# A change to a kernel

A Trainium2 kernel in Tile. Each change is traced through the code before it is run; then its result is given, and at the end why.

## The inputs

From the reference program:

~~~python
D_MODEL = 1024
BATCH = 1
SEQ = 512
DEPTH = 1
HEAD_DIM = 64
GDN_HEADS = 6
GDN_CONV = 4
GDN_CHUNK = 64
GDN_WIDTH = GDN_HEADS * HEAD_DIM
NSA_HEADS = 6
NSA_KV_HEADS = 2
NSA_GROUP = NSA_HEADS // NSA_KV_HEADS
NSA_WIDTH = NSA_HEADS * HEAD_DIM
NSA_KV_WIDTH = NSA_KV_HEADS * HEAD_DIM
CMP_LEN = 32
CMP_STRIDE = 16
CMP_HIDDEN = 256
SEL_BLOCK = 64
SEL_TOPK = 16
WINDOW = 512
Q_BLOCK = 128
FORCED_SCORE = 1e4
POOL_WINDOWS = (2, 4, 8, 16)
POOL_GROUP_DIM = 64
POOL_WIDTH = 4 * POOL_GROUP_DIM
D_MIX = GDN_WIDTH + NSA_WIDTH + POOL_WIDTH
IN_SPLITS = (3 * GDN_WIDTH, GDN_WIDTH, GDN_HEADS, GDN_HEADS, NSA_WIDTH, 6 * NSA_KV_WIDTH, 3 * NSA_HEADS, POOL_WIDTH)
D_IN = 3 * GDN_WIDTH + GDN_WIDTH + GDN_HEADS + GDN_HEADS + NSA_WIDTH + 6 * NSA_KV_WIDTH + 3 * NSA_HEADS + POOL_WIDTH
D_FF = 4 * D_MODEL
EPS = 1e-6
kernel_name = "hymba_gdn_nsa_pool_hybrid"
_drawn_inputs = setup_inputs
def setup_inputs(seed: int = 0) -> dict:
    key = jax.random.key(seed)
    keys = jax.random.split(key, 20)
    nrm = lambda k, shape, s: jax.random.normal(k, shape, jnp.float32) * s
    L = DEPTH
    x = nrm(keys[0], (BATCH, SEQ, D_MODEL), 1.0)
    norm_mix = 1.0 + nrm(keys[1], (L, D_MODEL), 0.02)
    w_in = nrm(keys[2], (L, D_MODEL, D_IN), D_MODEL ** -0.5)
    conv_w = nrm(keys[3], (L, GDN_CONV, 3 * GDN_WIDTH), GDN_CONV ** -0.5)
    a_log = jnp.log(jax.random.uniform(keys[4], (L, GDN_HEADS), jnp.float32, 1.0, 16.0))
    dt = jnp.exp(jax.random.uniform(keys[5], (L, GDN_HEADS), jnp.float32, math.log(1e-3), math.log(1e-1)))
    dt_bias = dt + jnp.log(-jnp.expm1(-dt))
    gdn_norm = 1.0 + nrm(keys[6], (L, HEAD_DIM), 0.02)
    nsa_q_norm = 1.0 + nrm(keys[7], (L, HEAD_DIM), 0.02)
    nsa_k_norm = 1.0 + nrm(keys[8], (L, 3, HEAD_DIM), 0.02)
    cmp_pos = nrm(keys[9], (L, 2, CMP_LEN, HEAD_DIM), 0.1)
    cmp_w1 = nrm(keys[10], (L, 2, CMP_LEN * HEAD_DIM, CMP_HIDDEN), (CMP_LEN * HEAD_DIM) ** -0.5)
    cmp_w2 = nrm(keys[11], (L, 2, CMP_HIDDEN, HEAD_DIM), CMP_HIDDEN ** -0.5)
    pool_w = nrm(keys[12], (L, len(POOL_WINDOWS), POOL_GROUP_DIM, POOL_GROUP_DIM), POOL_GROUP_DIM ** -0.5)
    pool_scale = 1.0 + nrm(keys[13], (L, POOL_WIDTH), 0.1)
    w_out = nrm(keys[14], (L, D_MIX, D_MODEL), (2 * DEPTH * D_MIX) ** -0.5)
    norm_ffn = 1.0 + nrm(keys[15], (L, D_MODEL), 0.02)
    w_ffn1 = nrm(keys[16], (L, D_MODEL, D_FF), D_MODEL ** -0.5)
    w_ffn2 = nrm(keys[17], (L, D_FF, D_MODEL), (2 * DEPTH * D_FF) ** -0.5)
    return {"x": x, "norm_mix": norm_mix, "w_in": w_in, "conv_w": conv_w, "a_log": a_log, "dt_bias": dt_bias,
            "gdn_norm": gdn_norm, "nsa_q_norm": nsa_q_norm, "nsa_k_norm": nsa_k_norm, "cmp_pos": cmp_pos,
            "cmp_w1": cmp_w1, "cmp_w2": cmp_w2, "pool_w": pool_w, "pool_scale": pool_scale, "w_out": w_out,
            "norm_ffn": norm_ffn, "w_ffn1": w_ffn1, "w_ffn2": w_ffn2}
def setup_inputs(seed=0):
    import zlib
    import numpy as np
    out = dict(_drawn_inputs(seed))
    spreads = {}
    factors = {'norm_mix': 4.423,
     'gdn_norm': 8.0,
     'nsa_q_norm': 8.0,
     'nsa_k_norm': 8.0,
     'cmp_pos': 11.716,
     'norm_ffn': 12.618,
     'pool_scale': 3.847}
    for name, (base, spread) in spreads.items():
        noise = np.random.default_rng([zlib.crc32(name.encode()), seed]).standard_normal(out[name].shape)
        drawn = base * np.exp(spread * noise) if base else spread * noise
        out[name] = __import__('jax').numpy.asarray(drawn.astype(out[name].dtype))
    for name, factor in factors.items():
        out[name] = (out[name] * factor).astype(out[name].dtype)
    return out
~~~

## The kernel

This version passes the check below. Parts that the changes do not touch are left out, as marked.

~~~python
from contextlib import ExitStack
import concourse.bass as bass
import concourse.tile as tile
from concourse import mybir
from concourse.bass import ts
from concourse.masks import make_identity
from concourse._compat import with_exitstack
F32 = mybir.dt.float32
F32R = mybir.dt.float32r
BF16 = mybir.dt.bfloat16
F16 = mybir.dt.float16
U16 = mybir.dt.uint16
I32 = mybir.dt.int32
AF = mybir.ActivationFunctionType
ALU = mybir.AluOpType
AX = mybir.AxisListType
PSUM = bass.MemoryType.PSUM
P = 128
T = 512
D = 1024
NT = T // P
KC = D // P
DFF = 4096
H = 6
HD = 64
NEG = -1e30
EPS = 1e-6
def f32v(ap):
    return ap.bitcast(F32)
@with_exitstack
def trunk_kernel(ctx, tc, x, norm_mix, w_in, conv_w, a_log, dt_bias, gdn_norm, nsa_q_norm, nsa_k_norm,
                 cmp_pos, cmp_w1, cmp_w2, pool_w, pool_scale, w_out, norm_ffn, w_ffn1, w_ffn2, out):
    nc = tc.nc
    V, S, G, PE, SY = nc.vector, nc.scalar, nc.gpsimd, nc.tensor, nc.sync
    def pool(name, bufs, side="left", space=None, reuse="tile"):
        kw = {} if space is None else {"space": space}
        return tc.tile_pool(name=name, bufs=bufs, side=side, reuse_waits=reuse, **kw)
    cst = ctx.enter_context(pool("cst", 1))
    sml = ctx.enter_context(pool("sml", 2))
    bank = ctx.enter_context(pool("bank", 1, space=PSUM))
    _n = [0]
    def nm(s):
        _n[0] += 1
        return f"{s}{_n[0]}"
    def banks(*ids):
        c = [0]
        def get():
            b_ = ids[c[0] % len(ids)]
            c[0] += 1
            return bank.tile([P, 512], F32, tag=f"b{b_}", name=nm("ps"))
        return get
# ... lines 52 to 55 left out
    def ctile(shape, dt, name):
        return cst.tile(shape, dt, tag=name, name=name)
    r2 = ctx.enter_context(pool("r2", 1))
    N2 = 25
    def t2(shape, name, dt=F32):
        return r2.tile(shape, dt, tag="t", name=nm(name), bufs=N2)
# ... lines 62 to 65 left out
    xin = xes.enter_context(pool("xin", 1, side="right"))
    ident = ctile([P, P], F32, "ident")
    make_identity(nc, ident)
    identb = ctile([P, P], BF16, "identb")
    rcp = ctile([P, 16], F32, "rcp")
    G.iota(rcp, [[1, 16]], base=1, channel_multiplier=0, allow_small_or_imprecise_dtypes=True)
    V.reciprocal(rcp, rcp)
    def bc(ap, name, n, tmp=True):
        t = xin.tile([P, n], F32, tag=name, name=name) if tmp else ctile([P, n], F32, name)
        SY.dma_start(t, ap.partition_broadcast(P))
        return t
    def rsqrt(y, a, n, p=P):
        V.tensor_single_scalar(y.bitcast(I32), a.bitcast(I32), 1, ALU.logical_shift_right)
        V.tensor_scalar(y.bitcast(I32), y.bitcast(I32), -1.0, float(0x5EF759DF - 0x80000000), ALU.mult, ALU.add)
        t = sml.tile([P, n], F32, tag=f"rs{n}", name=nm("rs"))[:p]
        for _ in range(3):
            if n == 1:
                V.scalar_tensor_tensor(t, y, a, y, ALU.mult, ALU.mult)
            else:
                V.tensor_tensor(t, y, y, ALU.mult)
                V.tensor_tensor(t, t, a, ALU.mult)
            V.scalar_tensor_tensor(y, t, -1.5, y, ALU.add, ALU.mult)
    late = []
    def load(parts, pl_=None, tag="", bufs=(1, 1, 4)):
# ... lines 90 to 92 left out
        hi, lo = (pl_.tile([P, nk, n], F32R, tag=t_ + tag, name=nm(t_), bufs=bufs[1]) for t_ in ("hi", "lo"))
        rs = []
        for k in range(0, nk, bufs[2]):
            r = pl_.tile([P, bufs[2], n], F32, tag="raw" + tag, name=nm("raw"), bufs=bufs[0])
            for c0, v in parts:
                late.append(SY.dma_start(r[:, :, c0:c0 + v.shape[-1]],
                                         v[k * P:(k + bufs[2]) * P].rearrange("(k p) n -> p k n", p=P)))
            rs.append((r, slice(k, k + bufs[2])))
        return rs, hi, lo
    def split(rs, hi, lo, e="AG"):
        for r, k in rs:
            {"A": S.copy, "V": V.tensor_copy, "G": G.tensor_copy}[e[0]](hi[:, k], r)
            {"V": V, "G": G}[e[1]].tensor_tensor(lo[:, k], r, f32v(hi[:, k]), ALU.subtract)
        return hi, lo
    def load_half(parts, tag="", bufs=(2, 2, 2), e="AG"):
        return split(*load(parts, tag=tag, bufs=bufs), e)
    def mm3(ps, ah, al, bh, bl, start, stop, **kw):
        PE.matmul(ps, ah, bh, start=start, stop=False, **kw)
        PE.matmul(ps, ah, bl, start=False, stop=False, **kw)
        PE.matmul(ps, al, bh, start=False, stop=stop, **kw)
    def split_rows(dst_h, dst_l, ps):
        S.copy(dst_h, ps)
        V.tensor_tensor(dst_l, ps, f32v(dst_h), ALU.subtract)
    kp = tc.keep_in_program_order
    def norm_sq(i):
        ss = sml.tile([P, 1], F32, tag="ss0", name=nm("ss"))
        sq = xin.tile([P, D], F32, tag="sq", name=nm("sq"))
        kp(S.activation(sq, xw[i], AF.Square, accum_out=ss))
        nr[i] = ss
    def norm_root(i):
        ss = nr[i]
        r, t = (sml.tile([P, 1], F32, tag=t_, name=nm(t_)) for t_ in ("r1", "rs1"))
# ... lines 125 to 135 left out
    def norm_b(i):
        scr = [t2([P, T], "scr") for _ in range(2)]
        for b in range(2):
            kp(V.scalar_tensor_tensor(scr[b], xt[i][b], nr[i][0], gmix[b], ALU.mult, ALU.mult))
        nps[i] = [pg() for _ in range(2)]
        for ps, sc in zip(nps[i], scr):
            for k in range(4):
                t_ = kp(PE.transpose(ps[:, ts(k, P)], sc[:, ts(k, P)], ident))
        return t_
    def norm_c(i):
        for q, ps in enumerate(nps[i]):
            c = slice(4 * q, 4 * q + 4), ts(i, P)
            p3 = ps.rearrange("p (k t) -> p k t", k=4)
            a_ = kp(S.copy(hTh[:, c[0], c[1]], p3))
            v_ = kp(V.tensor_tensor(hTl[:, c[0], c[1]], p3, f32v(hTh[:, c[0], c[1]]), ALU.subtract))
        return a_, v_
    hTh = hTp.tile([P, KC, T], F32R, tag="hTh", name="hTh")
    hTl = hTp.tile([P, KC, T], F32R, tag="hTl", name="hTl")
    win = w_in[0]
    slab_a = ([], [])
    def load_x(i):
        t = xin.tile([P, D], F32, tag=f"x{i}", name=f"x{i}")
        SY.dma_start(t, x[0, ts(i, P), :])
        xw[i] = t
        xt[i] = [t[:, ts(b, T)] for b in range(2)]
    def dma_a(q):
        rows = slice(512 * q, 512 * q + 512)
        return load([(0, win[rows, 1536:1804]), (268, win[rows, 2700:2718])], xin, f"a{q}")
    def hi_a(q):
        rs, hi, lo = ra[q]
        for r, k in rs:
            kp(S.copy(hi[:, k], r))
    def lo_a(q):
        rs, hi, lo = ra[q]
        for r, k in rs:
            kp(V.tensor_tensor(lo[:, k], r, f32v(hi[:, k]), ALU.subtract))
        for k in range(4):
            for c, t_ in enumerate((hi, lo)):
                slab_a[c].append(t_[:, k])
    xt, xw, ra, nr, nps = {}, {}, [], {}, {}
    one1 = xin.tile([1, 1], F32, tag="one1", name="one1")
# ... lines 177 to 179 left out
    grow = xin.tile([1, D], F32, tag="grow", name="grow")
    S.dma_start(grow, norm_mix[0:1, :])
    onep = xin.tile([1, P], F32, tag="onep", name="onep")
    V.memset(onep, 1.0)
    wps = pn()
    gmix = [pp_() for _ in range(2)]
    for n_ in (8, None, 8):
        if n_:
            for _ in range(n_):
                kp(PE.matmul(wps[:, 0:P], ident, ident, start=True, stop=True))
        else:
            for b in range(2):
                kp(PE.matmul(gmix[b], onep, grow[:, ts(b, T)], start=True, stop=True))
    for i in range(2):
        ra.append(dma_a(i))
        load_x(i + 1)
    load_x(3)
    BA = ctile([P, NT, 12], F32, "BA")
    gate = ctile([P, NT, 18], F32, "gate")
    aps = {}
    def proj_a(i, k0, k1):
        if k0 == 0:
            aps[i] = pm()
        ps = aps[i][:, :286]
        for k in range(k0, k1):
            ah, al = hTh[:, k, ts(i, P)], hTl[:, k, ts(i, P)]
            kp(PE.matmul(ps, ah, slab_a[0][k], start=k == 0, stop=False))
            kp(PE.matmul(ps, ah, slab_a[1][k], start=False, stop=False))
            kp(PE.matmul(ps, al, slab_a[0][k], start=False, stop=k == KC - 1))
    def block_mask(name, cond_pattern):
        t = ctile([P, P], F32, name)
        G.memset(t, 1.0)
        step, base, mult = cond_pattern
        G.affine_select(t, t, [[step, P]], ALU.is_ge, 0.0, base=base, channel_multiplier=mult)
        G.memset(t[0:64, 64:128], 0.0)
        G.memset(t[64:128, 0:64], 0.0)
        return t
    G.tensor_copy(identb, ident)
    sgt = block_mask("sgt", (-1, -1, 1))
    sle = block_mask("sle", (1, 0, -1))
    id2 = ctile([P, 64], F32, "id2")
    le64 = ctile([P, 64], F32, "le64")
    lvf = xin.tile([P, 7, 64], F32, tag="lvf", name="lvf")
    lv = ctile([P, 7, 64], U16, "lv")
    id16 = ctile([P, 64], F16, "id16")
    for p in range(2):
        h = slice(64 * p, 64 * p + 64)
        G.tensor_copy(id2[h], ident[h, h])
        G.tensor_copy(le64[h], sle[h, h])
    G.tensor_copy(id16, id2)
# ... lines 230 to 233 left out
    negf = xin.tile([P, P], F32, tag="negf", name="negf")
# ... lines 235 to 242 left out
    ngc = xin.tile([P, NT, 32], F32, tag="ngc", name="ngc")
# ... lines 244 to 250 left out
    G.affine_select(vld, vld, [[0, 1]], ALU.is_ge, 0.0, base=-31, channel_multiplier=1)
# ... lines 252 to 280 left out
    vrow = xin.tile([78, P], F32, tag="vrow", name="vrow")
# ... lines 282 to 286 left out
    ps = pn()
    PE.transpose(ps[:, :78], vrow, ident[:78, :78])
    vT = ctile([P, 78], F32, "vT")
    V.tensor_copy(vT, ps[:, :78])
    cwT = ctile([P, 36], F32, "cwT")
    V.tensor_scalar(cwT, vT[:, 0:36], 0.5, None, ALU.mult)
    qn_b = bc(nsa_q_norm[0], "qn_b", HD)
    kn_b = bc(nsa_k_norm[0].rearrange("a d -> (a d)"), "kn_b", 3 * HD)
# ... lines 295 to 300 left out
    gnh = ctile([P, HD], F32, "gnh")
    V.tensor_scalar(gnh, gn_b, 0.5, None, ALU.mult)
    for m in range(6):
        n = 1 << m
# ... lines 305 to 317 left out
        G.affine_select(v, v, [[2, 32], [0, 1]], ALU.is_ge, 0.0, base=0, channel_multiplier=-1)
    G.tensor_copy(lv, lvf)
    consts.close()
    yTh, yTl = [None] * KC, [None] * KC
    def y_tiles(cs):
        for c in cs:
            yTh[c], yTl[c] = t2([P, T], f"yTh{c}", F32R), t2([P, T], f"yTl{c}", F32R)
# ... lines 325 to 328 left out
    VC = ctile([96, 2, HD], F32, "VC")
    KCT = ctile([P, 2, 64], F32R, "KCT")
    kr = gdp.tile([P, NT, H, HD], F32, tag="kr", name="kr")
    qr = gdp.tile([P, NT, H, HD], F32, tag="qr", name="qr")
    vb = gdp.tile([P, NT, H, HD], F32, tag="vb", name="vb")
    zt = gdp.tile([P, NT, H, HD], F32, tag="zt", name="zt")
    def heads(ap, n):
        return ap.rearrange("p (h d) -> p h d", h=n)
    for i in range(NT):
        ps = aps[i]
# ... lines 339 to 345 left out
    def chunks(parts):
        for q in range(2):
            nsl[0] += 1
            hi, lo = load_half([(c0, v[4 * P * q:4 * P * q + 4 * P]) for c0, v in parts], e="AV")
            yield [(4 * q + k, hi[:, k], lo[:, k]) for k in range(4)]
    def proj_tok(parts, done):
        pss = [pm() for _ in range(2)]
        for ws in chunks(parts):
            for b, ps in enumerate(pss):
                for k, wh, wl in ws:
                    for i in range(2):
                        for n_, (a_, w_) in enumerate(((hTh, wh), (hTh, wl), (hTl, wh))):
                            PE.matmul(ps[:, ts(i, 256)], a_[:, k, ts(2 * b + i, P)], w_,
                                      start=(k == 0 and n_ == 0 and i == 0),
                                      stop=(k == KC - 1 and n_ == 2 and i == 1), skip_group_check=True)
                    yield 0.64
        done([ps.rearrange("p (i n) -> p i n", i=2) for ps in pss])
    def proj_feat(cols, done):
        pss = [pm() for _ in cols]
        for ws in chunks([(P * f, win[:, c:c + P]) for f, c in enumerate(cols)]
                         if len(cols) == 1 or cols[1] != cols[0] + P else [(0, win[:, cols[0]:cols[0] + 2 * P])]):
            for f, ps in enumerate(pss):
                for k, wh, wl in ws:
                    mm3(ps, wh[:, ts(f, P)], wl[:, ts(f, P)], hTh[:, k], hTl[:, k], k == 0, k == KC - 1)
                    yield 0.64
        yield from done(pss)
    Fs = {}
    def windows(pss):
        for a, ps in enumerate(pss):
            for kv in range(2):
                F = t2([P, 528], f"F{a}{kv}")
                G.memset(F[:, 504:528], 0.0)
                src = ps[64 * kv:64 * kv + 64]
                S.copy(F[0:64, 0:512], src)
                S.copy(F[64:128, 0:511], src[:, 1:512])
                Fs[a, kv] = F
        yield 0
    sp = ctile([P, NT, 12], F32, "sp")
    sp_e = ctile([P, NT, 12], F32, "sp_e")
    sp_u = ctile([P, NT, 12], F32, "sp_u")
    V.tensor_scalar(BA[:, :, 0:6], BA[:, :, 0:6], -1.0, None, ALU.mult)
    V.tensor_tensor(BA[:, :, 6:12], BA[:, :, 6:12], dt_b.unsqueeze(1).to_broadcast([P, NT, H]), ALU.add)
    V.scalar_tensor_tensor(sp_e, BA, -1.0, BA, ALU.mult, ALU.min)
    S.activation(sp_e, sp_e, AF.Exp)
    V.tensor_scalar(sp_u, sp_e, 1.0, None, ALU.add)
    S.activation(sp, sp_u, AF.Ln)
    V.tensor_scalar(sp_u, sp_u, -1.0, None, ALU.add)
    V.tensor_tensor(sp_e, sp_e, sp_u, ALU.subtract)
    V.tensor_tensor(sp, sp, sp_e, ALU.add)
    V.scalar_tensor_tensor(sp, BA, 0.0, sp, ALU.max, ALU.add)
    sbt = ctile([P, NT, H], F32, "sbt")
    S.activation(sbt, sp[:, :, 0:6], AF.Exp, scale=-0.5)
# ... lines 398 to 403 left out
    for n_, m_ in enumerate((sle, sgt, blk1)):
        PE.matmul(gsc[:, 24 * n_:24 * n_ + 24], m_, g2, start=True, stop=True)
    egc = ctile([P, 3, NT, H], F32, "egc")
    S.activation(egc.rearrange("p a i h -> p (a i h)"), gsc[:, 0:72], AF.Exp)
    ssk = ctile([P, NT, H], F32, "ssk")
    ssq = ctile([P, NT, H], F32, "ssq")
    def conv(kind, j, ps):
        t0 = {"q": 0, "k": 3, "v": 6}[kind] + j
        acc = t2([P, T], "acc")
        S.activation(acc, ps, AF.Copy, scale=cwT[:, 27 + t0:28 + t0])
# ... lines 414 to 418 left out
        V.scalar_tensor_tensor(acc, th, 1.0, acc, ALU.add, ALU.mult)
        tp = pn()
        for i in range(NT):
            PE.transpose(tp[:, ts(i, P)], acc[:, ts(i, P)], ident)
        t4 = tp.rearrange("p (i h d) -> p i h d", i=NT, h=2)
        hs = slice(2 * j, 2 * j + 2)
        if kind == "v":
# ... lines 426 to 428 left out
        S.copy(dst[:, :, hs, :], t4)
        S.activation(th, tp, AF.Square)
        V.tensor_reduce(ss[:, :, hs], th.rearrange("p (i h d) -> p i h d", i=NT, h=2), AX.X, ALU.add)
    def unit_norm(kind):
        ss, dst = (ssk, kr) if kind == "k" else (ssq, qr)
        V.tensor_scalar(ss, ss, 0.5, 0.5 * EPS, ALU.mult, ALU.add)
        rs = ctile([P, NT, H], F32, f"rs{kind}")
        rsqrt(rs.rearrange("p i h -> p (i h)"), ss.rearrange("p i h -> p (i h)"), 24)
        if kind == "k":
            V.tensor_tensor(rs, rs, sbt, ALU.mult)
        else:
            V.tensor_scalar(rs, rs, 0.125, None, ALU.mult)
        for i in range(NT):
            V.tensor_tensor(dst[:, i], dst[:, i], rs[:, i].unsqueeze(2).to_broadcast([P, H, HD]), ALU.mult)
    def prep_heads(src, kg, qn, dst):
        n = len(dst)
        X = [t2([P, 4, P], "X") for _ in range(NT)]
        for b in range(2):
            scr = t2([P, 2, 4, HD], "qks")
            s_ = scr[:, :, 0:n]
            ss = sml.tile([P, 2, n], F32, tag=f"ssp{n}", name=nm("ss"))
            r = sml.tile([P, 2, n], F32, tag=f"rp{n}", name=nm("r"))
# ... lines 451 to 454 left out
            if qn:
                V.tensor_scalar(r[:, :, 0:qn], r[:, :, 0:qn], 0.125, None, ALU.mult)
            V.tensor_tensor(s_, src[b], r.unsqueeze(3).to_broadcast([P, 2, n, HD]), ALU.mult)
            if qn < n:
# ... lines 459 to 465 left out
        for h, x0 in enumerate(dst):
            ps = pn()
            for i in range(NT):
                PE.transpose(ps[:, ts(i, P)], X[i][:, h, :], ident)
            XT[x0] = t2([P, T], "XT", F32R)
            if h < qn:
# ... lines 472 to 478 left out
    def flatten(a):
        f = [t2([P, 4, P], "fs", F32R) for _ in range(4)]
        for kv in range(2):
            fp = t2([P, 16, 32], "fp")
            v = Fs[a, kv].rearrange("p (n t) -> p n t", t=16)
            for hf in range(2):
                w = v[:, hf:hf + 32, :].rearrange("p n (j c) -> p j n c", c=2)[:, :, :, 0]
                V.tensor_tensor(fp[:, 8 * hf:8 * hf + 8], w,
                                vT[:, 38 + 16 * a + 8 * hf:46 + 16 * a + 8 * hf].unsqueeze(2).to_broadcast([P, 8, 32]),
                                ALU.add)
            for q in range(4):
# ... lines 490 to 494 left out
    def compress_half(a, q):
# ... lines 496 to 508 left out
        w2 = cmp_.tile([P, 2, HD], F32, tag="w2", name=nm("w2"))
        S.dma_start(w2, cmp_w2[0, a].rearrange("(m p) d -> p m d", p=P))
        hid = cmp_.tile([P, 256], F32, tag="hid", name=nm("hid"))
        S.copy(hid, acc[:, 0:256])
        hp_ = acc[:, 256:384]
        for m in range(2):
            PE.matmul(hp_[:, ts(m, 64)], hid[:, ts(m, P)], id2, start=True, stop=True)
        hh = cmp_.tile([P, 128], F32, tag="hh", name=nm("hh"))
        ht = cmp_.tile([P, 128], F32, tag="ht", name=nm("ht"))
# ... lines 518 to 520 left out
        if a == 0:
# ... lines 522 to 524 left out
            kcs = cmp_.tile([64, HD], F32, tag="kcs", name=nm("kcs"))
            ss = sml.tile([P, 1], F32, tag="ss1", name=nm("ss"))
            r = sml.tile([P, 1], F32, tag="r1", name=nm("r"))
# ... lines 528 to 531 left out
            kx = cmp_.tile([64, 2, P], F32, tag="hid", name=nm("kx"))
# ... lines 533 to 537 left out
            for b in range(2):
                PE.transpose(kq[:, ts(b, 64)], kx[:, b, :], ident[:64, :64])
            S.copy(KCT.rearrange("p k (b n) -> p b k n", b=2), kq[:, 0:128].rearrange("p (b k n) -> p b k n", b=2, k=2))
        else:
# ... lines 542 to 548 left out
    PW = ctile([P, 2, P], F32, "PW")
# ... lines 550 to 553 left out
    def pooling(f, ps):
        A = t2([P, 528], "pA")
        M = t2([P, T], "pM")
# ... lines 557 to 573 left out
        pp = pn()
        PE.matmul(pp, PW[:, f, :], M, start=True, stop=True)
        sc = vT[:, 36 + f:37 + f]
        S.activation(yTh[6 + f], pp, AF.Copy, scale=sc)
        V.scalar_tensor_tensor(yTl[6 + f], pp, sc, f32v(yTh[6 + f]), ALU.mult, ALU.subtract)
    def gate_z(c0, ps, src):
        for b in range(2):
            n = src[b].shape[-1]
            t = t2([P, 2, 256], "zs")[:, :, :n]
            S.activation(t, src[b], AF.Tanh, scale=0.5)
            zo = zt[:, 2 * b:2 * b + 2].rearrange("p i h d -> p i (h d)")[:, :, c0:c0 + n]
            V.scalar_tensor_tensor(zo, t, 1.0, src[b], ALU.add, ALU.mult)
            for i in range(2 * b, 2 * b + 2):
                z3 = zt[:, i, c0 // HD:(c0 + n) // HD, :]
                G.tensor_tensor(z3, z3, gnh.unsqueeze(1).to_broadcast([P, n // HD, HD]), ALU.mult)
    def vcopy(b0, pss):
        for b in range(2):
            if b not in Vt:
                Vt[b] = t2([P, 2, 4, HD], "Vt")
            S.copy(Vt[b][:, :, b0:b0 + 2, :], pss[b][:, :, 0:128].rearrange("p i (k d) -> p i k d", k=2))
    def conv_slab(cols):
        fs = {"q": 0, "k": 384, "v": 768, "u": 2718}
        def done(pss):
            for (kind, j), ps in zip(cols, pss):
                if kind == "u":
                    pooling(j, ps)
                else:
                    conv(kind, j, ps)
                    if kind != "v" and j == 2:
                        unit_norm(kind)
                yield 0.5
        yield from proj_feat([fs[k] + P * j for k, j in cols], done)
# ... lines 606 to 608 left out
    GB = dict(kT=2, D1=2, LT=4, QK=4, qdT=4, tmp=3, gls=2, vn=2, S=3, L16=4)
    for a in range(2):
        GB.update({f"X{a}": 1, f"IX{a}": 1, f"TT1{a}": 1, f"T{a}": 4, f"R{a}": 2})
    def bch(r):
        return r.unsqueeze(2).to_broadcast([P, H, HD])
    def bs(m):
        return m.unsqueeze(1).to_broadcast([P, 6, 64])
    def w1t(shape, name, tag=None, dt=F32):
        tag = tag or name
        pl_ = gs if tag in ("LT", "QK", "qdT", "gls", "vn", "S", "tmp") else gt
        return pl_.tile(shape, dt, tag=tag, name=nm(name), bufs=GB[tag])
    def hcol(s_):
        return 2 * (s_ % 3) + s_ // 3
    def v6(ps):
        return ps[:, 0:384].rearrange("p (s c) -> p s c", s=6)
    def head_T(src):
        ps = pp_()
        for j in range(3):
            PE.transpose(ps[:, ts(j, P)], src[:, 2 * j:2 * j + 2, :].rearrange("p a d -> p (a d)"), ident)
        return ps[:, 0:384].rearrange("p (j a t) -> p j a t", j=3, a=2)
    def decayed(dst, kT, qT, dec):
        for hp in range(2):
            kk = pp_()
            for j in range(3):
                for p in range(2):
                    PE.matmul(kk[halves[p], ts(j, 64)], kT[halves[hp], j, p], qT[halves[hp], j, p], start=True, stop=True)
            yield 0.3
            ss = slice(3 * hp, 3 * hp + 3)
            V.tensor_tensor(dst[:, ss], kk[:, 0:192].rearrange("p (s c) -> p s c", s=3), dec[:, ss], ALU.mult)
    def gdn_prep_k(i):
# ... lines 639 to 643 left out
        de = pp_()
        PE.matmul(de[:, 0:384], sgt, gU.rearrange("p a j c -> p (a j c)"), start=True, stop=False, skip_group_check=True)
        PE.matmul(de[:, 0:384], identb, bs(nm64), start=False, stop=True, skip_group_check=True)
        yield 0.9
        D1, LT = w1t([P, 6, 64], "D1"), w1t([P, 6, 64], "LT")
# ... lines 649 to 655 left out
        L16 = w1t([P, 6, 64], "L16", "L16", F16)
        V.tensor_scalar(L16, LT, -1.0, None, ALU.mult)
        grp[i] = dict(kT=kT, D1=D1, LT=LT, L16=L16)
        have.add(("k", i))
# ... lines 660 to 679 left out
    def sysmm(pb, lhsT, rhs):
        ps = pb()
        for s_ in range(6):
            for p in range(2):
                PE.matmul(ps[halves[p], ts(s_, 64)], lhsT(halves[p], s_), rhs(halves[p], s_), start=True, stop=True)
        return v6(ps)
    def at(t):
        return lambda h, s_: t[h, s_]
    WI = [[gt.tile([P, 6, 64], F16, tag=f"W{a}{m}", name=f"W{a}{m}") for m in range(7)] for a in range(2)]
# ... lines 689 to 692 left out
    def gdn_solve(i):
        d = grp[i]
        LT = d["LT"]
        ln = i % 2
        pb = (pga, pgb)[ln]
        def tl(name, tag, dt=F32):
            return w1t([P, 6, 64], name, f"{tag}{ln}", dt)
        T16, TT16 = WI[ln][0], WI[ln][6]
        V.copy_predicated(TT16, bs(lv[:, 6]), d["L16"])
        for m in range(6):
            W = WI[ln][m]
# ... lines 704 to 714 left out
        X, IX = tl("X", "X"), tl("IX", "IX")
        def residual():
            V.tensor_tensor(IX, bs(id2), X, ALU.subtract)
            r = tl("R", "R", F16)
            V.tensor_tensor(r, IX, sysmm(pb, lambda h, s_: LT[h, s_], at(X)), ALU.subtract)
            return r
# ... lines 721 to 739 left out
    def gdn_step(t, St):
        sides = []
        for a in range(2):
            if 0 <= t - a < 2 * NT:
                i, p = divmod(t - a, 2)
                sides.append((grp[i], i, halves[p], halves[1 - p], 3 * a, slice(a, H, 2)))
        rows, nrows = (slice(0, P), slice(0, P)) if len(sides) == 2 else sides[0][2:4]
        ps = ps_()
        p3 = ps[:, 0:384].rearrange("p (a s c) -> p a s c", a=2, s=3)
        for j in range(3):
            for d, i, h, nh, s0, hs in sides:
                PE.matmul(ps[h, ts(j, HD)], d["TT"][h, s0 + j], vb[h, i, hcol(s0 + j)], start=(j == 0), stop=False,
                          skip_group_check=True)
        for j in range(3):
            for d, i, h, nh, s0, hs in sides:
                PE.matmul(ps[h, ts(j, HD)], kr[h, i, s0 + j], St[h, j], start=False, stop=(j == 2),
                          skip_group_check=True)
        yield 0.4
        vn = w1t([P, 3, HD], "vn")
        V.tensor_copy(vn[rows], p3[rows, 0])
        Sn = St
        if t < 2 * NT:
# ... lines 762 to 765 left out
            for j in range(3):
                for d, i, h, nh, s0, hs in sides:
                    PE.matmul(ps[nh, 192 + HD * j:192 + HD * j + HD], qr[h, i, hcol(s0 + j)], vn[h, j], start=True, stop=True)
            if t == 0:
                V.memset(Sn[sides[0][2]], 0.0)
            V.tensor_tensor(Sn[nrows], p3[nrows, 1], gls[nrows], ALU.add)
            yield 0.2
        for a_ in range(2):
            for j in range(3):
                for d, i, h, nh, s0, hs in sides:
                    PE.matmul(ps[h, ts(j, HD)], (d["qdT"][h, s0 // 3, j], d["QK"][h, s0 + j])[a_],
                              (St[h, j], vn[h, j])[a_], start=(j == 0 and a_ == 0), stop=(j == 2 and a_ == 1),
                              skip_group_check=True)
        for d, i, h, nh, s0, hs in sides:
            S.copy(vb[h, i, hs], p3[h, 0])
        yield 0.4
        return Sn
    def gdn_out(i):
        o = vb[:, i]
        sq = w1t([P, H, HD], "sq", "tmp")
        ss = sml.tile([P, H], F32, tag="ss6", name=nm("ss"))
        r = sml.tile([P, H], F32, tag="r6", name=nm("r"))
# ... lines 788 to 793 left out
        ps = go()
        for j in range(3):
            PE.transpose(ps[:, ts(j, P)], o[:, 2 * j:2 * j + 2].rearrange("p a d -> p (a d)"), ident)
        for j in range(3):
            split_rows(yTh[j][:, ts(i, P)], yTl[j][:, ts(i, P)], ps[:, ts(j, P)])
    def now(gen):
        for _ in gen:
            pass
    def side_by_side(*tracks):
        tracks = [[0.0, n, g] for n, g in tracks]
        while tracks:
            blocked = set()
            while True:
                if len(blocked) == len(tracks):
                    blocked.clear()
                t = min((t for t in tracks if id(t) not in blocked), key=lambda t: t[0] / t[1])
                c = next(t[2], None)
                if c is None:
                    tracks.remove(t)
                    break
# ... lines 814 to 817 left out
    def tok4(ps, n):
        return [p_.rearrange("p i (h d) -> p i h d", h=n) for p_ in ps]
    def slabs():
# ... lines 821 to 828 left out
        yield from conv_slab((("u", 1),))
        prep_heads([zt[:, 2 * b:2 * b + 2, 0:4] for b in range(2)], None, 4, (0, 1, 2, 3))
        yield from proj_tok([(0, win[:, 1804:1932]), (128, win[:, 2188:2316])],
                            lambda ps: prep_heads(tok4(ps, 4), 1, 2, (4, 5, 6, 8)))
        def kw(ps):
            vcopy(0, ps)
            prep_heads([p_[:, :, 128:256].rearrange("p i (h d) -> p i h d", h=2) for p_ in ps], 2, 0, (10, 12))
        yield from proj_tok([(0, win[:, 2316:2572])], kw)
        def vw(ps):
            vcopy(2, ps)
            gate_z(0, ps, [p_[:, :, 128:256] for p_ in ps])
# ... lines 840 to 842 left out
    def until(*names):
        while not have.issuperset(names):
            yield -1
    def in_turn(gens):
        gens = list(gens)
        while gens:
            for g_ in list(gens):
                c = next(g_, None)
                if c is None:
                    gens.remove(g_)
                else:
                    yield c
    def solves():
        for i in range(2):
            yield from gdn_prep_k(i)
        for ab in ((0, 1), (2, 3)):
            yield from until(*(("k", i) for i in ab))
            yield from in_turn(gdn_solve(i) for i in ab)
            have.add(ab)
    def preps():
        yield from until("q")
        for i in range(4):
            if i == 2:
                yield from gdn_prep_k(2)
                yield from gdn_prep_k(3)
            yield from gdn_prep_q(i)
    def scans():
        yield from until("v")
        St = w1t([P, 3, HD], "S")
        V.memset(St, 0.0)
        for t in range(2 * NT + 1):
            yield from until((0, 1) if t < 4 else (2, 3))
            if t == 4:
                y_tiles((0, 1, 2))
            St = yield from gdn_step(t, St)
    def compress():
        yield from until("F")
        for a in range(2):
            for q in range(2):
                yield from compress_half(a, q)
    for c_ in ((("k", 0), ("k", 1)), (("k", 2), ("q", 0))):
        now(conv_slab(c_))
    first.close()
    slabs2 = late[-1]
    flat = []
    side_by_side((90, solves()), (100, preps()), (102.0, slabs()), (10, compress()), (80, scans()))
    for i in range(NT):
        gdn_out(i)
    rgt0.close()
    gte.close()
    x2p = ctx.enter_context(pool("x2p", 1, side="right"))
    x2 = [x2p.tile([P, D], F32, tag=f"x2{i}", name=f"x2{i}") for i in range(NT)]
    wr = ctx.enter_context(pool("wr", 2, side="right"))
    nwe = ExitStack()
    nw = nwe.enter_context(pool("nw", 2, side="right"))
    wop = [nwe.enter_context(pool(f"wo{n}", n, side="right")) for n in (4, 6)]
    gd.close()
    fe = ExitStack()
    wq = fe.enter_context(pool("wq", 2))
    pn, pt_, pa = banks(0, 1), banks(2, 6), banks(7)
    def cmp_probs(kv):
        s3 = nw.tile([P, 12, 32], F32, tag="s3", bufs=1, name=nm("s3"))
        for i0 in range(0, 12, 6):
            sc = pn()
            for n_ in range(i0, i0 + 6):
                PE.matmul(sc[:, ts(n_ - i0, 64)], XT[3 * kv + n_ // 4][:, ts(n_ % 4, P)], KCT[:, kv], start=(n_ == i0),
                          stop=(n_ == i0 + 5), skip_group_check=True)
            sv = sc[:, 0:384].rearrange("p (s b n) -> p b s n", b=2, n=32)
            V.tensor_tensor(s3[:, i0:i0 + 6], sv[:, 0], ngcb3.rearrange("p (s n) -> p s n", n=32)[:, i0:i0 + 6], ALU.add)
            V.tensor_tensor(s3[:, i0:i0 + 6], sv[:, 1], s3[:, i0:i0 + 6], ALU.add)
        mx = sml.tile([P, 12], F32, tag="mx12", name=nm("mx"))
        sm = sml.tile([P, 12], F32, tag="sm12", name=nm("sm"))
        pc = nw.tile([P, NT, 3, 32], F32, tag="pc", bufs=1, name=nm("pc"))
        V.tensor_reduce(mx, s3, AX.X, ALU.max)
        pv = pc.rearrange("p i g n -> p g i n")
        for gg in range(3):
            V.tensor_tensor(pv[:, gg], s3[:, 4 * gg:4 * gg + 4], mx[:, 4 * gg:4 * gg + 4].unsqueeze(2).to_broadcast([P, 4, 32]),
                            ALU.subtract)
        S.activation(pc, pc, AF.Exp)
        V.tensor_reduce(sm, pc.rearrange("p i g n -> p (i g) n"), AX.X, ALU.add)
        V.reciprocal(sm, sm)
        s2 = sm.rearrange("p (i g) -> p i g", g=3)
        V.tensor_tensor(s2, s2, gate.rearrange("p i (h c) -> p i h c", c=3)[:, :, 3 * kv:3 * kv + 3, 0], ALU.mult)
        V.tensor_tensor(sm[:, 0:3], sm[:, 0:3], vld.to_broadcast([P, 3]), ALU.mult)
        V.tensor_tensor(pc.rearrange("p i g n -> p (i g) n"), pc.rearrange("p i g n -> p (i g) n"),
                        sm.unsqueeze(2).to_broadcast([P, 12, 32]), ALU.mult)
        tp = pt_()
        for i in range(NT):
            PE.transpose(tp[0:96, ts(i, P)], pc[:, i].rearrange("p g n -> p (g n)"), ident)
        pt = nw.tile([96, T], F32, tag=f"pcT{kv}", bufs=1, name=nm("pcT"))
        S.copy(pt, tp[0:96])
        return pt
    BLKS = ([(0, i) for i in range(4)], [(1, i) for i in range(1, 4)] + [(3, 3)], [(2, 2), (2, 3)])
    def probs(h, br, out):
        kv = h // 3
        kb = 6 + 4 * br + 2 * kv
        sm = sml.tile([P, NT], F32, tag="sm4", bufs=4, name=nm("sm"))
        for i in range(NT):
            n = (i + 1) * P
            sc = pn()
            PE.matmul(sc[:, 0:n], XT[h][:, ts(i, P)], XT[kb][:, 0:n], start=True, stop=False)
            PE.matmul(sc[:, 0:n], XT[h][:, ts(i, P)], XT[kb + 1][:, 0:n], start=False, stop=False)
            PE.matmul(sc[:, n - P:n], identb, negb, start=False, stop=True)
            mx = sml.tile([P, 1], F32, tag="mx", bufs=4, name=nm("mx"))
            V.tensor_reduce(mx, sc[:, 0:n], AX.X, ALU.max, negate=True)
            p_ = nw.tile([P, n], F32, tag=f"P{i}", name=nm("P"))
            S.activation(p_, sc[:, 0:n], AF.Exp, bias=mx, accum_out=sm[:, i:i + 1])
            out.append(p_)
            yield 0.11 * (i + 1)
        V.reciprocal(sm, sm)
        V.tensor_tensor(sm, sm, gate[:, :, 3 * h + 1 + br], ALU.mult)
        for i in range(NT):
            if i == 3:
                S.mul(out[i], out[i], sm[:, i:i + 1])
            else:
                V.tensor_scalar(out[i], out[i], sm[:, i:i + 1], None, ALU.mult)
    def values(acc, h, br, Ps):
        a = h % 2
        for b, blks in enumerate(BLKS):
            n = len(blks) * P
            tp = pt_()
            for c, (k, i) in enumerate(blks):
                PE.transpose(tp[:, ts(c, P)], Ps[i][:, ts(k, P)], ident)
            pt = nw.tile([P, n], F32, tag=f"pt{b}", name=nm("pt"))
            if b == 1:
                V.tensor_copy(pt, tp[:, :n])
            else:
                S.copy(pt, tp[:, :n])
            yield 0.4
            c = 0
            while c < len(blks):
                k, i = blks[c]
                m = sum(1 for x_ in blks if x_[0] == k)
                PE.matmul(acc[halves[a], i * P:(i + m) * P], Vt[k // 2][:, k % 2, 2 * br + h // 3, :],
                          pt[:, c * P:(c + m) * P], start=False, stop=(br == 1 and k == 2), skip_group_check=True)
                c += m
            yield 0.4
    def attentions():
        last = iter(())
        for pr in range(3):
            hd = (2 * pr, 2 * pr + 1)
            for h in hd:
                if h % 3 == 0:
                    pcT[h // 3] = cmp_probs(h // 3)
            acc = pa()
            for br in range(2):
                for h in hd:
                    Ps = []
                    yield from in_turn((probs(h, br, Ps), last))
                    if br == 0 and h == hd[0]:
                        for a, h_ in enumerate(hd):
                            r = slice(32 * (h_ % 3), 32 * (h_ % 3) + 32)
                            PE.matmul(acc[halves[a]], VC[r, h_ // 3], pcT[h_ // 3][r], start=True, stop=False,
                                      skip_group_check=True)
                    last = values(acc, h, br, Ps)
                    if br == 1 and h == hd[1]:
                        last = finish(last, pr, acc)
        yield from last
    def finish(gen, pr, acc):
        yield from gen
        y_tiles((3 + pr,))
        split_rows(yTh[3 + pr], yTl[3 + pr], acc)
        have.add(("y", 3 + pr))
    pcT = {}
    wo = {}
    def load_w(pl_, view, tag, e):
        n, m = view.shape[1:]
        hi, lo = (pl_.tile([P, n, m], F32R, tag=tag if tag == "wo" else t_ + tag, name=nm(t_ + tag)) for t_ in ("h", "l"))
        for k in range(0, n, 1024 // m):
            k = slice(k, k + 1024 // m)
            r = wr.tile([P, 1024 // m, m], F32, tag="raw", name=nm("raw"))
            SY.dma_start(r, view[:, k])
            split([(r, k)], hi, lo, e)
        return hi, lo
    def load_wo(*cs):
        for c in cs:
            wo[c] = load_w(wop[c < 4], w_out[0, ts(c, P), :].unsqueeze(1), "wo", "AV")
    w1s = []
    PASS = [(6,7),(0,1,2),(3,4,5)]
    def load_w1(q):
        return load_w(wq, w_ffn1[0, :, 256 * q:256 * q + 256].rearrange("(k p) n -> p k n", p=P), "w1", "AV")
    po = banks(4, 5), banks(4, 5, 6)
    def out_tile(cl, i, hf):
        cs = slice(512 * hf, 512 * hf + 512)
        ps = po[cl[-1] < 6]()
        for n_, c in enumerate(cl):
            mm3(ps, yTh[c][:, ts(i, P)], yTl[c][:, ts(i, P)], wo[c][0][:, 0, cs], wo[c][1][:, 0, cs],
                n_ == 0, n_ == len(cl) - 1)
        V.tensor_tensor(x2[i][:, cs], ps, x2[i][:, cs], ALU.add)
    def out_part(cl, hf):
        for i in range(NT):
            out_tile(cl, i, hf)
            yield 0.64 * len(cl)
    def out_gdn():
        for cl in PASS[:-1]:
            load_wo(*cl)
            if cl is PASS[0]:
                for i in range(NT):
                    SY.dma_start(x2[i], x[0, ts(i, P), :])
            yield from until(*(("y", c) for c in cl if 2 < c < 6))
            for hf in range(2):
                yield from out_part(cl, hf)
        load_wo(*PASS[-1])
        w1s.extend(load_w1(q) for q in range(2))
    side_by_side((60, attentions()), (60, out_gdn()))
    pt_, pm = banks(0, 1), banks(2, 3, 7)
    h2h = [t2([P, T], "h2h", F32R) for _ in range(KC)]
    h2l = [t2([P, T], "h2l", F32R) for _ in range(KC)]
    def x2_norm(i):
        sq = nw.tile([P, D], F32, tag="sq", bufs=1, name=nm("sq"))
        ss, r, t = (sml.tile([P, 1], F32, tag=t_, name=nm(t_)) for t_ in ("ssx", "rx", "tx"))
        S.activation(sq, x2[i], AF.Square, accum_out=ss)
        V.tensor_scalar(ss, ss, 0.5 / D, 0.5 * EPS, ALU.mult, ALU.add)
        V.tensor_single_scalar(r.bitcast(I32), ss.bitcast(I32), 1, ALU.logical_shift_right)
        V.tensor_scalar(r.bitcast(I32), r.bitcast(I32), -1.0, float(0x5EF759DF - 0x80000000), ALU.mult, ALU.add)
        for _ in range(3):
            (V if i == NT - 1 else G).tensor_scalar(t, r, r, ss, ALU.mult, ALU.mult)
            (V if i == NT - 1 else G).tensor_scalar(r, t, -1.5, r, ALU.add, ALU.mult)
        dg = nw.tile([P, P], F32, tag="dg", name=nm("dg"))
        V.tensor_scalar(dg, ident, r, None, ALU.mult)
        return dg
    def x2_T(i, dg):
        for hf in range(2):
            tp = pt_()
            for k in range(4):
                PE.matmul(tp[:, ts(k, P)], x2[i][:, ts(4 * hf + k, P)], dg, start=True, stop=True)
            ks = [(k, vT[:, 70 + k:71 + k], tp[:, ts(k % 4, P)]) for k in range(4 * hf, 4 * hf + 4)]
            for k, gk, t_ in ks:
                S.activation(h2h[k][:, ts(i, P)], t_, AF.Copy, scale=gk)
            for k, gk, t_ in ks:
                V.scalar_tensor_tensor(h2l[k][:, ts(i, P)], t_, gk, f32v(h2h[k][:, ts(i, P)]), ALU.mult, ALU.subtract)
    dg = None
    for i in range(NT):
        for hf in range(2):
            out_tile(PASS[-1], i, hf)
        if i:
            x2_T(i - 1, dg)
        dg = x2_norm(i)
    x2_T(NT - 1, dg)
    nwe.close()
    gp = fe.enter_context(pool("gp", 1, side="right"))
    NE = 8
    FE = DFF // NE // P
    NP = FE // 2
    def ffn1(ps, w, f, tok):
        for k in range(KC):
            mm3(ps[:, tok], w[0][:, k, ts(f, P)], w[1][:, k, ts(f, P)], h2h[k][:, tok], h2l[k][:, tok],
                k == 0, k == KC - 1)
    def b_parts(src):
        hi, lo = (gp.tile([P, NP, T], F32R, tag=t_, name=nm(t_), bufs=6) for t_ in ("bh", "bl"))
        S.copy(hi, src)
        V.tensor_tensor(lo, src, f32v(hi), ALU.subtract)
        return hi, lo
    def a_parts(n, src):
        hi, lo = (t2([P, NP, 256], t_, F32R) if (n, t_) in IN_R2 else gp.tile([P, NP, 256], F32R, tag=f"{t_}{n}",
                                                                                name=nm(t_)) for t_ in ("ah", "al"))
        S.copy(hi, src)
        G.tensor_tensor(lo, src, f32v(hi), ALU.subtract)
        return hi, lo
    IN_R2 = [(n, "ah") for n in range(1, 8)] + [(n, "al") for n in (1, 2)]
    def w2_parts(e):
        raw = [gp.tile([P, NP, D], F32, tag=f"w2r{a}", name=nm("w2r")) for a in range(2)]
        for q in range(NP):
            for a in range(2):
                c = (e * FE + 2 * q + a) * P
                SY.dma_start(raw[a][:, q], w_ffn2[0, c:c + P, :])
        (b11, b12), (b21, b22) = ([r[:, :, ts(d, T)] for d in range(2)] for r in raw)
        t1 = gp.tile([P, NP, T], F32, tag="t1", name=nm("t1"))
        B = {}
        B[1] = b_parts(b11)
        B[2] = b_parts(b21)
        V.tensor_tensor(t1, b12, b11, ALU.subtract)
        B[5] = b_parts(t1)
        V.tensor_tensor(t1, b22, t1, ALU.subtract)
        B[6] = b_parts(t1)
        V.tensor_tensor(b21, b21, t1, ALU.subtract)
        B[3] = b_parts(b22)
        V.tensor_tensor(b12, b22, b12, ALU.subtract)
        B[7] = b_parts(b12)
        B[4] = b_parts(b21)
        return B
    tok = [slice(0, 256), slice(256, 512)]
    acc = {}
    for e in range(NE):
        gF = gp.tile([P, NP, 2, T], F32, tag="gF", name=nm("gF"))
        fl = []
        for q in range(e * NP, (e + 1) * NP):
            w = w1s.pop(0) if w1s else load_w1(q)
            fl += [(w, 0), (w, 1)]
        def relu2(ps, n):
            o = gF[:, n // 2, n % 2]
            S.activation(o, ps, AF.Relu)
            S.activation(o, o, AF.Square)
        n0 = 0
        if e == 0:
            pss = [pm() for _ in range(3)]
            for t_ in tok:
                for ps, (w, f) in zip(pss, fl):
                    ffn1(ps, w, f, t_)
            for n0, ps in enumerate(pss):
                relu2(ps, n0)
            n0 = 3
            pm = banks(4, 5)
        for n in range(n0, FE):
            ps = pm()
            ffn1(ps, *fl[n], slice(0, T))
            relu2(ps, n)
        B = w2_parts(e)
        (a11, a12), (a21, a22) = ([gF[:, :, f, t_] for f in range(2)] for t_ in tok)
        A = {}
        s1, s2, s4, s3 = (gp.tile([P, NP, 256], F32, tag="gS", name=nm("gS"), bufs=3) for _ in range(4))
        for n, t_ in ((1, a11), (2, a12)):
            A[n] = a_parts(n, t_)
        V.tensor_tensor(s1, a21, a22, ALU.add)
        A[5] = a_parts(5, s1)
        V.tensor_tensor(s2, s1, a11, ALU.subtract)
        A[6] = a_parts(6, s2)
        V.tensor_tensor(s4, a12, s2, ALU.subtract)
        A[3] = a_parts(3, s4)
        V.tensor_tensor(s3, a11, a21, ALU.subtract)
        A[7] = a_parts(7, s3)
        A[4] = a_parts(4, a22)
        X, Y, Z = (0, 1), (2, 3), (6, 7)
        for n, bk, first, outs in ((1, X, True, ((0, 0),)), (2, Z, True, ((0, 0),)), (5, Y, True, ((1, 1),)), (6, X, False, ((0, 1),)),
                                   (3, Y, False, ((0, 1),)), (7, X, False, ((1, 1),)), (4, X, False, ((1, 0),))):
            if first:
                for t_ in range(2):
                    acc[bk, t_] = bank.tile([P, 512], F32, tag=f"b{bk[t_]}", name=nm("ps"))
            for q in range(NP):
                for t_ in range(2):
                    c = ts(t_, P)
                    mm3(acc[bk, t_], A[n][0][:, q, c], A[n][1][:, q, c], B[n][0][:, q], B[n][1][:, q],
                        first and q == 0, q == NP - 1, skip_group_check=True)
            for th, d in outs:
                for t_ in range(2):
                    i, cs = 2 * th + t_, slice(512 * d, 512 * d + 512)
                    V.tensor_tensor(x2[i][:, cs], acc[bk, t_], x2[i][:, cs], ALU.add)
                    if e == NE - 1 and n in (2, 3, 7, 4):
                        SY.dma_start(out[0, ts(i, P), cs], x2[i][:, cs])
    fe.close()
_INS = ["x", "norm_mix", "w_in", "conv_w", "a_log", "dt_bias", "gdn_norm", "nsa_q_norm", "nsa_k_norm", "cmp_pos",
        "cmp_w1", "cmp_w2", "pool_w", "pool_scale", "w_out", "norm_ffn", "w_ffn1", "w_ffn2"]
_OUTS = [((1, 512, 1024), "float32")]
def kernel(**inputs):
    import numpy as _np
    import concourse.bacc as _bacc
    import concourse.tile as _tile
    from concourse import mybir as _mybir
    from concourse.bass_utils import run_bass_kernel_spmd as _run
    nc = _bacc.Bacc("TRN2", target_bir_lowering=False, num_devices=1, dynamic_dma_scratch_size=2048)
    arrays, args = {}, []
    for name in _INS:
        a = _np.ascontiguousarray(inputs[name])
        arrays[f"in_{name}_dram"] = a
        args.append(nc.dram_tensor(f"in_{name}_dram", a.shape, _mybir.dt.from_np(a.dtype), kind="ExternalInput").ap())
    for i, (shape, dtype) in enumerate(_OUTS):
        dt = _mybir.dt.from_np(_np.dtype(dtype))
        args.append(nc.dram_tensor(f"out_{i}_dram", shape, dt, kind="ExternalOutput").ap())
    with _tile.TileContext(nc, schedule_with_timeline_sim=True) as tc:
        trunk_kernel(tc, *args)
    r = _run(nc, [arrays], core_ids=[0])
    return r.results[0]["out_0_dram"]
~~~

## The check

Each version is built for the chip and then run in the instruction-level simulator with its race detector on. The run must end, and the outputs must be finite and agree with the reference within bounds. A version can fail by a data race, a semaphore race, a deadlock, NaN or inf, wrong values, a read of memory that it has not written, or a refusal by the build. The simulator fills memory that was never written with NaN and refuses most reads of bytes that still belong to an earlier tile. Tile gives a tile its slot at its first write; tiles of one tag take their slots in the order in which the code first writes them, while other ready work may be reordered; a deadlock over slots is found when the kernel is built.

## Change 1, to the kernel above

~~~diff
--- before.py
+++ after.py
@@ -1060,25 +1060,30 @@
             (V if i == NT - 1 else G).tensor_scalar(r, t, -1.5, r, ALU.add, ALU.mult)
         dg = nw.tile([P, P], F32, tag="dg", name=nm("dg"))
         V.tensor_scalar(dg, ident, r, None, ALU.mult)
-        return dg
-    def x2_T(i, dg):
+        rps = pt_()[:, 0:P]
+        PE.matmul(rps, ones, dg, start=True, stop=True)
+        S.copy(rows[:, ts(i, P)], rps)
+    def x2_T(i):
         for hf in range(2):
             tp = pt_()
             for k in range(4):
-                PE.matmul(tp[:, ts(k, P)], x2[i][:, ts(4 * hf + k, P)], dg, start=True, stop=True)
+                PE.transpose(tp[:, ts(k, P)], x2[i][:, ts(4 * hf + k, P)], ident)
             ks = [(k, vT[:, 70 + k:71 + k], tp[:, ts(k % 4, P)]) for k in range(4 * hf, 4 * hf + 4)]
             for k, gk, t_ in ks:
                 S.activation(h2h[k][:, ts(i, P)], t_, AF.Copy, scale=gk)
             for k, gk, t_ in ks:
                 V.scalar_tensor_tensor(h2l[k][:, ts(i, P)], t_, gk, f32v(h2h[k][:, ts(i, P)]), ALU.mult, ALU.subtract)
-    dg = None
+    ones = nw.tile([P, P], F32, tag="ones", bufs=1, name="ones")
+    G.memset(ones, 1.0)
+    rows = x2p.tile([P, T], F32, tag="rows", name="rows")
     for i in range(NT):
         for hf in range(2):
             out_tile(PASS[-1], i, hf)
         if i:
-            x2_T(i - 1, dg)
-        dg = x2_norm(i)
-    x2_T(NT - 1, dg)
+            x2_T(i - 1)
+            x2_norm(i - 1)
+    x2_T(NT - 1)
+    x2_norm(NT - 1)
     nwe.close()
     gp = fe.enter_context(pool("gp", 1, side="right"))
     NE = 8
@@ -1131,7 +1136,7 @@
             fl += [(w, 0), (w, 1)]
         def relu2(ps, n):
             o = gF[:, n // 2, n % 2]
-            S.activation(o, ps, AF.Relu)
+            V.scalar_tensor_tensor(o, ps, 0.0, rows, ALU.max, ALU.mult)
             S.activation(o, o, AF.Square)
         n0 = 0
         if e == 0:
~~~

### Trace

1. The diff, hunk by hunk.
- `x2_norm`: no longer returns `dg`. It takes a `pt_()` bank (tag b0 or b1), multiplies `ones` by `dg` into columns 0:128, and ScalarE copies the result to `rows[:, ts(i, P)]`.
- `x2_T(i)`: the matmul with `dg` becomes a transpose with `ident`, so r leaves `h2h`/`h2l`.
- Setup: `ones` [128,128] F32 in `nw` (512 B), memset by GpSimd; `rows` [128,512] F32 in `x2p` (2048 B).
- Loop: `x2_T(i-1)` now runs before `x2_norm(i-1)`, with a last pair for token tile 3.
- `relu2`: ScalarE Relu becomes VectorE `max(ps, 0) * rows` into `gF`; the ScalarE Square stays.

2. Is the algebra the same? Before, h2 = x2 · r · g, and the FFN took relu(W1ᵀh2)². Now h2 = x2 · g, and r[t] multiplies relu(z) before the square. The two agree only if r[t] > 0. In `x2_norm`, `ss` holds a/2, with a = mean square + EPS. The integer step gives −(bits>>1) + (0x5EF759DF − 0x80000000). For bits>>1 = 0x1F800000 this is −0x4088A621, whose pattern is 0xBF7759DF, a negative float. Each Newton step multiplies by (t − 1.5), about −1, so the sign flips. `range(3)` flips three times: negative, positive, negative, positive. r ends positive and relu(r·z) = r·relu(z). The suspicion about sign closes there.

3. Does `rows` hold r by token in every partition? `dg = ident * r` has r[k] at (k,k). `matmul(out, lhsT, rhs)` gives lhsT.T @ rhs, as the Trainium skill's TensorE page states. With `ones` stationary, out[m, n] = Σ_k 1·dg[k, n] = r[n], for all 128 m. Trip i=0 writes columns 0:128, i=1 128:256, i=3 384:512. In `relu2`, `ps` is the output of `ffn1`: the stationary operand is the weight with 128 features, and the moving operand is `h2h[k][:, tok]`, so features lie on partitions and tokens on columns. `rows[f, t] = r[t]` is therefore the right orientation, and the four trips cover all 512 columns.

4. Transposes. `PE.transpose(tp[:, ts(k, P)], x2[i][:, ts(4*hf+k, P)], ident)` gives x2ᵀ in 128-column pieces: k=0 at 0:128, k=3 at 384:512, one bank. Input, identity and output are all F32. The following lines scale by `vT[:, 70+k]`, the per-feature gain, as before. The old product was x2ᵀ·dg, so only r is missing, as step 2 needs. The values no longer carry r, but the hi/lo split is relative, and fp32 holds them without overflow.

5. Loop trips. i=0: `out_tile` for both halves, no call. i=1: `out_tile(1)`, `x2_T(0)`, `x2_norm(0)`. i=3: `x2_T(2)`, `x2_norm(2)`. After the loop: `x2_T(3)`, `x2_norm(3)`. Each call reads `x2[i]` after the VectorE adds of `out_tile(i)`, and Tile orders those reads. With i=3 the VectorE branch `i == NT - 1` is taken; with 0 to 2, GpSimd works on SBUF operands only.

6. Banks. `pt_` is `banks(0, 1)`. Tiles go: x2_T(0) b0, b1; rps(0) b0; x2_T(1) b1, b0; rps(1) b1; x2_T(2) b0, b1; rps(2) b0; x2_T(3) b1, b0; rps(3) b1. Could this lock up? `rps(0)` waits for the ScalarE and VectorE reads of the first `tp`, which need only x2 and vT. x2_T(1)'s second `tp` on b0 waits for `S.copy(rows...)` of rps(0), whose chain is Square, GpSimd steps, `dg`, matmul; none needs a later x2_T. `out_tile` uses b4 to b6 and the FFN uses b2, b3 and b7 at first, so neither meets this chain. The later accumulators X = (0, 1) come after in first-write order. No cycle appears.

7. Does `rps` have stale accumulation? It is a single matmul with `start=True`, so it overwrites its output. The copy reads only 0:128, all written. The PSUM page's hazard, a second group's first matmul clearing bits in the bank, has no open group to hurt, because the tile owns the bank.

8. First writers of the new names. `ones` is fully written by `G.memset(ones, 1.0)` before any call to `x2_norm`. `rows` is written by four copies before the first `relu2` in the code; VectorE reads all 512 columns, so it depends on all four. The closures use `rows`, `ones` and the rebound `pt_`, all assigned before the calls. The `rows` in `dma_a` and `gdn_step` are locals. `rows` lives in `x2p`, entered on `ctx`, so `nwe.close()` does not free it. `ones` is in `nw`, and its last read is rps(3)'s matmul, before the close; `gp` reusing those bytes waits on that read and that read does not depend on `gp`.

9. The new VectorE instruction. `V.scalar_tensor_tensor(o, ps, 0.0, rows, ALU.max, ALU.mult)`: `o` is `gF[:, n//2, n%2]`, [128,512]; `ps` is [128,512] PSUM; `rows` is [128,512] SBUF. Only one tensor comes from PSUM, which the skill's PSUM page permits on VectorE. All start at partition 0. The neighbour on ScalarE, Square in place, follows by a tracked dependency on `o`.

10. `gF` has one slot. The first writer for e=1 is now VectorE rather than ScalarE. It waits for e=0's readers: `a_parts` copies, GpSimd subtracts, and VectorE `s1`, `s2`, `s4` and `s3`. All precede it in the code and none waits for e=1. For e=0, n=0..2 go through `pss` in banks 2, 3 and 7, and n=3 through bank 4; every one is read by the VectorE line once. The bank release passes from ScalarE to VectorE, and Tile tracks either.

11. Space in the last phase, bytes per partition. r2 25·2112 = 52800; wq 32768; wr 8192; x2p 16384 + 2048 = 18432. gp: bh/bl 49152, a-parts 5·2048 = 10240, w2r 16384, t1 4096, gF 8192, gS 6144, sum 94208. The total is 206400. Printed `cst` tiles add roughly 8 KB, and `sml` about 1.7 KB. Active SBUF is 229376, less the kernel's 2048 scratch setting gives 227328. About 11 KB remains for unprinted constants, which the visible names (blk1, negb, nm64, ngcb3) do not approach. The attention phase is smaller: `nw` is near 33 KB plus 40 KB of wo, against gp's 92 KB. r2's 25 slots are unchanged.

12. Partly omitted functions do not bear on the touched lines. No fault was found. The riskiest new access is VectorE's read of `rows` in the first `relu2`, covered by `S.copy(rows[:, ts(i, P)], rps)` for i = 0 to 3, including the last `x2_norm(NT - 1)`. The result is forecast to agree with the reference; the remaining doubt is unprinted space.

Verdict before the run: it passes the check (chance of passing: 90 in 100).

### Result

The version passed the check. It also gave the right result on a Trainium2 chip.

## Why change 1 passed

A near version deadlocked:

~~~text
DeadlockException: Deadlock detected!
Tile hw11081_6211 (needed by I-6215, InstTensorCopy from kernel.py::104) is waiting for a slot of tag 'hw1' of pool 'wq' (bufs=2); all of that tag's slots are held by hw1891_5268, hw1895_5278.
Tile raw1087_6223 (needed by I-6224, InstDMACopy from kernel.py::1014) is waiting for a slot of tag 'raw' of pool 'wr' (bufs=2); all of that tag's slots are held by raw1083_6213, raw1084_6217.
Tile ps1018_5734 (needed by I-5735, InstMatmult from kernel.py::110) is waiting for a slot of tag 'b6' of pool 'bank' (bufs=1); all of that tag's slots are held by ps997_5579.
[cut]
~~~

From that version to this one:

~~~diff
--- before.py
+++ after.py
@@ -1061,6 +1061,7 @@
         dg = nw.tile([P, P], F32, tag="dg", name=nm("dg"))
         V.tensor_scalar(dg, ident, r, None, ALU.mult)
-        PE.matmul(rps[:, ts(i, P)], ones, dg, start=True, stop=True)
-        S.copy(rows[:, ts(i, P)], rps[:, ts(i, P)])
+        rps = pt_()[:, 0:P]
+        PE.matmul(rps, ones, dg, start=True, stop=True)
+        S.copy(rows[:, ts(i, P)], rps)
     def x2_T(i):
         for hf in range(2):
@@ -1076,5 +1077,4 @@
     G.memset(ones, 1.0)
     rows = x2p.tile([P, T], F32, tag="rows", name="rows")
-    rps = bank.tile([P, 512], F32, tag="b6", name=nm("ps"))
     for i in range(NT):
         for hf in range(2):
~~~

The easiest place to break is the PSUM bank of the row-broadcast matmul. Here each `x2_norm` call takes its own tile, `rps = pt_()[:, 0:P]`, from `banks(0, 1)`, and `S.copy(rows[:, ts(i, P)], rps)` frees it within that trip.

The near version made one tile of tag `b6` before the loop. Its first write, in `x2_norm(0)`, took the slot, and its last read was the copy in `x2_norm(3)`. `out_tile(PASS[-1], ...)` rotates over `banks(4, 5, 6)`. The eight tiles of pass (0,1,2) come first, so the last pass gets b6, b4, b5, b6, b4, b5, b6, b4: the first tile of `out_tile(3)` needs b6. `x2_norm(3)` needs `x2[3]` from that tile, so neither moves.

The message agrees. Counting `nm` from ps997 (`rps`), ps1018 is that first tile of `out_tile(3)`, waiting on `b6` held by ps997_5579. The `hw1` and `raw` lines are likely consequences: the w1 loads back up behind the FFN, which cannot finish without the tokens of `x2_T(3)`.

The deciding rule, slot at first write and `bufs=1` per bank tag, comes from the code, the check's text and the message. In the passing version nothing on b0 or b1 waits for a later trip.

The trace in hindsight. The forecast was right. Step 6 decided it: it listed the bank of every `pt_` tile, saw that `out_tile` keeps to b4 to b6, and found that `rps(0)`'s release needs no later `x2_T`. Recounted: three sign flips, 94208 bytes for gp, 206400 in total and the b0/b1 sequence all agree with the code. The room left in step 11 and the doubt in step 12 rested on unprinted constants, a guess; the build that passed settles that the tiles fit. The chip run gave the right result, which bears out the sign and orientation found in steps 2 and 3.

To carry over. When a loop-long PSUM tile replaces per-trip tiles, or the reverse, check whether the tile's bank is also in the rotation that a later trip must use before the tile's last read.
